# A change to a kernel

A Trainium2 kernel in raw Bass. Each change is traced through the code before it is run; then its result is given, and at the end why.

## The inputs

From the reference program:

~~~python
D_MODEL = 1024
BATCH = 1
SEQ = 128
DEPTH = 2
DEC_BATCH = 1
DEC_SEQ = 512
PAST_LEN = 128
GRID_W = 64
N_MIXERS = 2
N_DA = (DEPTH + 1) // 2
N_ML = DEPTH // 2
DA_HEADS = 8
DA_DK = 64
DA_DV = 2 * DA_DK
DA_QK = DA_HEADS * 2 * DA_DK
DA_V = DA_HEADS * DA_DV
ML_HEADS = 4
ML_DK = D_MODEL // 2 // ML_HEADS
ML_DV = D_MODEL // ML_HEADS
ML_QK = ML_HEADS * ML_DK
ML_V = ML_HEADS * ML_DV
ML_GATES = 2 * 2 * ML_HEADS
ML_IN = 2 * ML_QK + 2 * ML_V + ML_GATES
ML_CHUNK = 64
CONV_W = 3
D_FF = 2816
Q_BLOCK = 128
ROPE_THETA = 10000.0
ALPHA = (2 * DEPTH) ** 0.25
BETA = (8 * DEPTH) ** -0.25
EPS = 1e-5
kernel_name = 'hybrid_diffattn_mlstm_dit_step'
~~~

The reference program's inputs, by name, type and shape:

~~~text
x_prompt: float32 [1, 128, 1024]
x_sample: float32 [1, 512, 1024]
c: float32 [1, 1024]
cache_k: float32 [1, 1, 128, 8, 2, 64]
cache_v: float32 [1, 1, 128, 8, 128]
state_C: float32 [1, 1, 2, 4, 128, 256]
state_n: float32 [1, 1, 2, 4, 128]
state_m: float32 [1, 1, 2, 4]
c_ctx: float32 [1024]
ada_w: float32 [2, 1024, 6144]
ada_b: float32 [2, 6144]
ln_g: float32 [2, 2, 1024]
ln_b: float32 [2, 2, 1024]
da_w_qkv: float32 [1, 1024, 3072]
da_lam: float32 [1, 4, 64]
da_subln: float32 [1, 128]
da_w_o: float32 [1, 1024, 1024]
ml_w_in: float32 [1, 1024, 3088]
ml_conv_w: float32 [1, 3, 1024]
ml_conv_b: float32 [1, 1024]
ml_b_gate: float32 [1, 16]
ml_norm_w: float32 [1, 4, 256]
ml_w_out: float32 [1, 1024, 1024]
ffn_w_up: float32 [2, 1024, 5632]
ffn_conv_w: float32 [2, 3, 5632]
ffn_conv_b: float32 [2, 5632]
ffn_w_down: float32 [2, 2816, 1024]
~~~

## The kernel

This version passes the check below. Parts that the changes do not touch are left out, as marked.

~~~python
import math
from contextlib import ExitStack
import numpy as np
import concourse.bass as bass
from concourse import mybir
F32 = mybir.dt.float32
F32R = mybir.dt.float32r
ALU = mybir.AluOpType
ACT = mybir.ActivationFunctionType
AX = mybir.AxisListType
P = 128
D = 1024
# ... lines 13 to 16 left out
TP = CTX + LAT
HALF = TP // 2
DFF = 2816
GH = DFF // P // 2
WMAX = GH * P
DA_HEADS, DK = 8, 64
ML_HEADS, MDK, MDV = 4, 128, 256
# ... lines 24 to 47 left out
V_M0 = V_N0 + 2 * ML_HEADS
V_BG = V_M0 + 2 * ML_HEADS
# ... lines 50 to 53 left out
U_WO = U_QKV + 3 * DA_HEADS
U_FFN0 = U_WO + KT
U_MLIN = U_FFN0 + 2 * (2 * GH + KT)
U_MLOUT = U_MLIN + 6 * ML_HEADS
U_FFN1 = U_MLOUT + KT
U_END = U_FFN1 + 2 * (2 * GH + KT)
# ... lines 60 to 67 left out
PIECES = ((0, 0, L0, 0, 0), (0, L0, HALF, L0, 1), (1, 0, HALF, HALF, 1))
# ... lines 69 to 84 left out
def _ml_uses():
    order = [("a", 0), ("a", 1), ("g", 0)]
    for h in range(ML_HEADS):
# ... lines 88 to 96 left out
        if h + 1 < ML_HEADS:
            order.append(("a", 2 * h + 2))
    order += [("t", 5 * ML_HEADS - 1), ("c", ML_HEADS - 1), ("s", ML_HEADS - 1)]
    return {u: n for n, u in enumerate(order)}
MUSE = _ml_uses()
def _ml_unit(what, h):
    if what in "qk":
        return (0 if h == 0 else 6 * h - 2) + "qk".index(what)
    o = 4 if h < ML_HEADS - 1 else 2
    return 2 + 6 * h + (int(what[1]) if what[0] == "v" else o + int(what[1]))
ML_ORDER = [at for _, at in sorted((_ml_unit(what, h), 6 * h + c) for h in range(ML_HEADS)
                                   for c, what in enumerate(("q", "k", "v0", "v1", "o0", "o1")))]
GCOL = ((0, 4), (32, 12), (64, 0), (96, 8))
def hybrid_step(nc, a, o):
    ctx = ExitStack()
    with ctx:
# ... lines 113 to 122 left out
        whi = [sb(f"whi{k}", [P, WMAX], F32R) for k in range(2)]
# ... lines 124 to 134 left out
        nst = sb("nst", [P, 2, ML_HEADS])
# ... lines 136 to 138 left out
        rs = sb("rs", [P, 2, HALF])
# ... lines 140 to 182 left out
        with ExitStack() as s:
# ... lines 184 to 204 left out
            gq = sb("gq", [P, 16, 2, ML_HEADS], F32, s)
# ... lines 206 to 220 left out
        pj = [ps(f"pj{k}", [P, 2, 512]) for k in range(1)]
        with ExitStack() as s:
            pj.append(ps("pj1", [P, 2, 512], s))
# ... lines 224 to 237 left out
        with ExitStack() as s:
            mS = ps("mS", [P, 2, 512], s)
            mT = ps("mT", [P, 2, 512], s)
            mO = ps("mO", [P, 2, 512], s)
# ... lines 242 to 244 left out
        w_hi, w_lo = sem("w_hi"), sem("w_lo")
        part_used, part_hi, part_lo = sem("part_used"), sem("part_hi"), sem("part_lo")
# ... lines 247 to 261 left out
        sx_ready, mu_done, musq_ready, sq_ready, ss_ready, va_done, var_ready, rstd_ready, rstd_psum, xn_ready = (
            sem(n) for n in ("sx_ready", "mu_done", "musq_ready", "sq_ready", "ss_ready", "va_done", "var_ready", "rstd_ready",
                             "rstd_psum", "xn_ready"))
# ... lines 265 to 277 left out
        (wg_in, wg_clear, tri_in, wgh_ready, wg_ready, g_done, g_copied, ax_ready, ln_ready, lf_ready, a_ready, gm_ready, gx_ready,
         gq_ready, ab_ready, mt_full, mt_free, ms_done, ma_ready, mk_ready, me_ready, mat_hi, mo_full, mo_free,
         msq_ready, mrstd, mconv, msilu, mq_hi, ml_split, mc_hi, c0_in, c0_split, mv_full, mv_hi, mv_lo, c_out, mout_done, sig_ready) = (
            sem(n) for n in (
                "wg_in", "wg_clear", "tri_in", "wgh_ready", "wg_ready", "g_done", "g_copied", "ax_ready", "ln_ready", "lf_ready", "a_ready",
                "gm_ready", "gx_ready", "gq_ready", "ab_ready", "mt_full", "mt_free", "ms_done", "ma_ready", "mk_ready",
                "me_ready", "mat_hi", "mo_full", "mo_free", "msq_ready", "mrstd", "mconv", "msilu", "mq_hi",
# ... lines 285 to 292 left out
        def _(sp):
            sp.dma_start(vec[:, :], a["vecs"]).then_inc(vec_in, 16)
            sp.dma_start(ident[:, :], a["mats"][:, 0]).then_inc(const_in, 16)
            def load(src, pair, k, width, first=False):
                if not first:
                    sp.wait_ge(w_lo, 2 * pair + k - 1)
# ... lines 299 to 367 left out
            load_ffn(0, U_FFN0)
            sp.dma_start(wgf[:, :, :], a["w_gate"]).then_inc(wg_in, 16)
            sp.dma_start(trm[:, :, :], a["mats"][:, 4:6]).then_inc(tri_in, 16)
            for v, at in enumerate(ML_ORDER):
                load(a["w_mlin"][at], (U_MLIN + v) // 2, v % 2, D)
            load_run(a["w_mlout"], U_MLOUT, KT, D)
            load_ffn(1, U_FFN1)
# ... lines 375 to 383 left out
            sp.wait_ge(c_out, 32 * ML_HEADS)
        @block.gpsimd
        def _(pool):
            nc.gpsimd.memset(ones[:, :], 1.0)
            nc.gpsimd.memset(mean_w[:, :], 1.0 / D).then_inc(ones_ready, 1)
            def split_run(base, n, width):
                def body(i):
                    for k in range(2):
                        pool.wait_ge(w_hi, base + 2 * i + k + 1)
                        nc.gpsimd.tensor_tensor(wlo[k][:, 0:width], wraw[k][:, 0:width],
                                                whi[k][:, 0:width].bitcast(F32), ALU.subtract).then_inc(w_lo, 1)
                loop(pool, n // 2, body)
            def split_ffn(base, n, first):
                b = base + 2 * GH + KT
                for j in range(KT):
                    if j == 0:
                        pool.wait_ge(w_lo, base + first + 1)
# ... lines 401 to 407 left out
            def output_lo(src, h_inst, n, early):
# ... lines 409 to 414 left out
                nc.gpsimd.tensor_tensor(wlo[0][:, 0:CUT * P], wraw[0][:, 0:CUT * P], whi[0][:, 0:CUT * P].bitcast(F32),
# ... lines 416 to 419 left out
            def out_split(base, n, width, first):
                for i in range(first, KT):
# ... lines 422 to 424 left out
                    nc.gpsimd.tensor_tensor(wlo[k][:, c0:width], wraw[k][:, c0:width],
                                            whi[k][:, c0:width].bitcast(F32), ALU.subtract).then_inc(w_lo, 1)
# ... lines 427 to 446 left out
            def split_one(v, width):
                pool.wait_ge(w_hi, v + 1)
                nc.gpsimd.tensor_tensor(wlo[v % 2][:, 0:width], wraw[v % 2][:, 0:width],
                                        whi[v % 2][:, 0:width].bitcast(F32), ALU.subtract).then_inc(w_lo, 1)
# ... lines 451 to 457 left out
            out_split(U_WO, 0, D, 2)
            split_run(U_FFN0, 2, D)
            h_lo(2)
            split_ffn(U_FFN0, 1, 2)
            split_run(U_MLIN, 2, D)
            h_lo(3)
            for j in range(KT):
                split_one(U_MLIN + 2 + j, D)
                residual(j)
            split_run(U_MLIN + 2 + KT, 6 * ML_HEADS - KT, D)
            output_lo(O32m, 4, 1, CUT)
            out_split(U_MLOUT, 2, D, 2)
            split_run(U_FFN1, 2, D)
            h_lo(5)
            split_ffn(U_FFN1, 3, 2)
            pool.wait_ge(mur_ready, 1)
            for j in SIDE:
                x = X[:, j, :]
                nc.gpsimd.tensor_tensor(x, x, ss[:, :], ALU.subtract)
                pool.drain()
                if j == SIDE[0]:
                    pool.wait_ge(rstd_ready, 4)
                nc.gpsimd.tensor_tensor(x, x, rs[:, :, :].rearrange("p a b -> p (a b)"), ALU.mult).then_inc(side_ready, 1)
        @block.tensor
        def _(pe):
            mm = nc.tensor.matmul
            def tile(pair, k, ks, n_k=KT, src=None, pairs=1, read=None, spare=None, terms=(0, 1, 2), weights=None):
                v = 2 * pair + k
                hi, lo = src or (Hh, Hl)
                out = pj[k if pairs == 2 else 0]
                if weights:
                    pe.wait_ge(*weights)
                elif ks[0] == 0 and terms[0] == 0:
                    pe.wait_ge(w_lo, v + 1)
                if ks[0] == 0 and terms[0] == 0:
                    if read is None and (not isinstance(v, int) or v > 0):
                        read = (pj_copied, v)
                    if read:
                        pe.wait_ge(*read)
                for j in ks:
                    wh, wl = (w[:, j * P:(j + 1) * P] for w in spare or (whi[k], wlo[k]))
                    for n in terms:
                        w, x = ((wh, hi), (wl, hi), (wh, lo))[n]
                        for c in range(2):
                            last = mm(out[:, c, 0:HALF], w, x[:, j, c * HALF:(c + 1) * HALF],
                                      start=(j == 0 and n == 0), stop=(j == n_k - 1 and n == 2))
                if ks[-1] == n_k - 1 and terms[-1] == 2:
                    last.then_inc(tile_done, 1)
                return last
            FULL = range(KT)
            def first_pair(pair, ready, base, inst, js=FULL, reads=((), ())):
                for j in js:
                    pe.wait_ge(h_hi, KT * inst + j + 1)
                    for k in range(2):
                        tile(pair, k, [j], pairs=2, read=reads[k], terms=(0, 1))
                    pe.wait_ge(ready, base + j + 1)
                    for k in range(2):
                        tile(pair, k, [j], pairs=2, terms=(2,))
            def block(b, n, out, conds, bufs, landed, used, at):
                for kp in range(4):
                    u = at + kp
                    pe.wait_ge(landed[u % len(bufs)], 16 * (u // len(bufs) + 1))
                    for r in range(2):
                        g = 32 * ((2 * kp + r) % 4)
                        last = mm(out[g:g + 32, :], conds[:, 2 * kp + r, PAD - 2 * b:PAD - 2 * b + 32], bufs[u % len(bufs)][:, r, :],
                                  start=(b == 0 and kp < 2), stop=(b == n - 1 and kp >= 2))
                    last.then_inc(used, 1)
            def ada_block(n):
                k = 0 if n < 4 else 1
                block(n - 4 * k, 6 if k else 4, prow[k], conda, awr, aw_landed, aw_used, 4 * n)
            def ada_turn(k):
                pe.wait_ge(row_copied, k + 1)
                w = 12 if k else 8
                for q in range(4):
                    last = mm(pmod[k][:, q, 0:w], arow[:, q * P:(q + 1) * P], pick[:, 0:w], start=True, stop=True)
                last.then_inc(row_turned, 1)
            def ffn_block(n):
                block(n % RUN, RUN, pfrow, condf, fwr, fw_landed, fw_used, 4 * n)
            def ffn_turn(half):
                pe.wait_ge(frow_copied, half + 1)
# ... lines 538 to 543 stand in the diff
                    pe.wait_ge(rstd_psum, n)
                for c in range(2):
                    mm(st_mu[:, c, 0:HALF], mean_w[:, :], sx[:, c * HALF:(c + 1) * HALF], start=True, stop=False)
                pe.wait_ge(ss_ready, ADDS * (n + 1))
                for c in range(2):
                    mm(st_va[:, c, 0:HALF], mean_w[:, :], ss[:, c * HALF:(c + 1) * HALF], start=True, stop=False)
                pe.wait_ge(pj_added, 2 + KT * (RUNS[n] + 1))
                for c in range(2):
                    last = mm(st_mu[:, c, 0:HALF], mean_w[:, :], X[:, LAST, c * HALF:(c + 1) * HALF], start=False, stop=True)
                last.then_inc(mu_done, 1)
                pe.wait_ge(sq_ready, KT * (n + 1))
                for c in range(2):
                    last = mm(st_va[:, c, 0:HALF], mean_w[:, :], sqj[LAST % 2][:, c * HALF:(c + 1) * HALF], start=False, stop=True)
                last.then_inc(va_done, 1)
            def ffn(layer, base, h_inst):
                for half in range(2):
                    b = base + half * (2 * GH + KT)
                    def up(i, spare=None):
                        for k in range(2):
                            tile(b // 2 + i, k, FULL, pairs=2, read=(pj_copied, copied + 2 * i + k - 1), spare=None if k else spare)
                    copied, added = 3 * DA_HEADS + (2 * layer + half) * 2 * GH + layer * 6 * ML_HEADS, KT * (1 + 2 * layer + half + layer)
                    pe.wait_ge(pj_added, added + 2)
                    if half == 0:
                        first_pair(b // 2, h_ready, KT * h_inst, (0, 2, 3, 5)[h_inst])
                        up(1, (wnh, wnl))
                    else:
                        up(0)
                        up(1)
                    if layer:
                        with pe.Fori(2, GH) as i:
                            up(i)
                    else:
                        if half == 0:
                            pe.wait_ge(cond_padded, 2)
                        for i in range(2, 2 + RUN):
                            up(i)
                            ffn_block(RUN * half + i - 2)
                        up(9)
                        ffn_turn(half)
                        up(10)
                    def down(i):
                        for k in range(2):
                            tile((b + 2 * GH) // 2 + i, k, range(GH), GH, (Gh, Gl), pairs=2, read=(pj_added, added + 2 * i + k + 1))
                    d = (b + 2 * GH) // 2
                    for k, js in ((0, range(GH - 1)), (1, range(4)), (0, (GH - 1,)), (1, range(4, GH))):
                        for j in js:
                            pe.wait_ge(g_ready, GH * (2 * layer + half) + j + 1)
                            tile(d, k, [j], GH, (Gh, Gl), pairs=2, read=(pj_copied, copied + 2 * GH - 1 + k))
                    with pe.Fori(1, KT // 2) as i:
                        down(i)
            pe.wait_ge(ones_ready, 1)
            pe.wait_ge(cond_padded, 1)
            for n in range(4):
                ada_block(n)
            ada_turn(0)
            def qkv(v, ks):
                tile(v // 2, v % 2, ks)
            def scores(h, st):
                idx, par, i = 5 * h + st, h % 2, QT[st]
                if idx > 0:
                    pe.wait_ge(exp_ready, idx)
                if idx == 1:
                    pe.wait_ge(mods_ready, 1)
                if i == 4:
                    pe.wait_ge(qk_ready, 2 * h + 2)
                    spans = [(0, C0, C0 + CTX, 0), (640, C0, C0 + CTX, 1)]
                    q0 = C0
                else:
                    spans = [(512, L0 + 512, KW, 0), (0, L0, L0 + 512, 0), (1024, L0 + 384, KW, 1), (640, L0, L0 + 384, 1)]
                    q0 = L0 + i * P
                for at, k0, k1, m in spans:
                    r = slice(DK * m, DK * (m + 1))
                    if i < 4 and at == 640:
                        pe.wait_ge(sc_part, 4 * h + i + 1)
                    for n, (q, kk) in enumerate(((Qh, Kh), (Qh, Kl), (Ql, Kh))):
                        last = mm(psS[:, at:at + k1 - k0], q[par][r, q0:q0 + P], kk[par][r, k0:k1],
                                  start=(n == 0), stop=(n == 2))
                    if i < 4 and at == 512:
                        last.then_inc(sc_part, 1)
                last.then_inc(sc_done, 1)
# ... lines 624 to 634 left out
            def values_ctx(h):
# ... lines 636 to 639 left out
                for n, (v_, t_) in enumerate(((Vh, Aph), (Vh, Apl), (Vl, Aph))):
                    last = mm(psO[:, 0:CTX], v_[par][:, 5, :], t_[:, :], start=(n == 0), stop=(n == 2))
                last.then_inc(o_full, 1)
            def values_lat(h):
# ... lines 644 to 646 left out
                for c in range(5):
                    for n, (v_, t_) in enumerate(((Vh, Ah), (Vh, Al), (Vl, Ah))):
                        last = mm(psO[:, :], v_[par][:, c, :], t_[:, c, :], start=(c == 0 and n == 0),
                                  stop=(c == 4 and n == 2))
                last.then_inc(o_full, 1)
            def rms(h):
                pe.wait_ge(osq_ready, h + 1)
                t_wait(USE["r", h])
                for c in range(2):
                    last = mm(psT[:, c, 0:HALF], ones[:, :], ss[:, c * HALF:(c + 1) * HALF], start=True, stop=True)
# ... lines 657 to 680 left out
                if prev:
                    values_lat(h - 1)
                scores(h, 1)
                turn_v(h)
                if nxt:
                    qkv(k, [2, 3, 4])
                turn(h, 0)
                if nxt:
                    qkv(k, [5, 6])
                if last:
                    wo([0, 1])
                scores(h, 2)
                if nxt:
                    qkv(k, [7])
                turn(h, 1)
                values_ctx(h)
                if nxt:
                    qkv(v, [0, 1, 2, 3])
                if last:
                    wo([2, 3])
                scores(h, 3)
                if nxt:
                    qkv(v, [4])
                turn(h, 2)
                if nxt:
                    qkv(v, [5, 6, 7])
                if last:
                    wo([4])
                scores(h, 4)
                if nxt2:
                    qkv(q2, [0])
                turn(h, 3)
                if last:
                    wo([5]).then_inc(part_used, 1)
                if nxt2:
                    qkv(q2, [1, 2, 3])
                if prev:
                    rms(h - 1)
                if nxt2:
                    qkv(q2, [4, 5, 6])
            first_pair(0, h_ready, 0, 0)
            ada_block(4)
            ada_block(5)
            qkv(2, [0, 1, 2, 3])
            ada_block(6)
            qkv(2, [4, 5, 6, 7])
            qkv(3, [0, 1])
            ada_block(7)
            qkv(3, [2, 3])
            ada_block(8)
            qkv(3, [4, 5])
            ada_block(9)
            qkv(3, [6])
            ada_turn(1)
            for h in range(DA_HEADS):
                head(h)
            def out_unit(k, ks):
                if k:
                    pe.wait_ge(exp_ready, 5 * DA_HEADS)
                for j in ks:
                    pe.wait_ge(h_hi, KT + j + 1)
                    tile(U_WO // 2, k, [j], pairs=2, read=(pj_added, 2), terms=(0, 1))
                    pe.wait_ge(o_ready, j + 1)
                    tile(U_WO // 2, k, [j], pairs=2, terms=(2,))
            out_unit(1, [0])
            turn(DA_HEADS - 1, 4)
            out_unit(1, [1, 2])
            values_lat(DA_HEADS - 1)
            out_unit(1, [3, 4])
            rms(DA_HEADS - 1)
            out_unit(0, [6])
            out_unit(1, [5, 6])
            def project_rest(base, n, added):
                v = base // 2 + 1
                tile(v, 0, range(CUT), pairs=2, read=(pj_added, added + 3), weights=(part_lo, n + 1))
                tile(v, 0, range(CUT, KT), pairs=2, weights=(w_lo, base + 3))
                tile(v, 1, FULL, pairs=2, read=(pj_added, added + 4))
                with pe.Fori(2, KT // 2) as i:
                    for k in range(2):
                        tile(base // 2 + i, k, FULL, pairs=2, read=(pj_added, added + 2 * i + k + 1))
# ... lines 761 to 768 stand in the diff
                if MUSE[use] > 0:
                    pe.wait_ge(mt_free, MUSE[use])
            def unit(what, h, ks, terms=(0, 1, 2)):
                v = U_MLIN + _ml_unit(what, h)
                tile(v // 2, v % 2, ks, read=(pj_copied, MCOP + _ml_unit(what, h)), terms=terms)
            def gates(j, terms):
                for n in terms:
                    x, w = ((Hh, wgh), (Hh, wgl), (Hl, wgh))[n]
                    for c in range(2):
                        last = mm(mS[0:GROWS, c, 0:HALF], w[:, j, :], x[:, j, c * HALF:(c + 1) * HALF],
                                  start=(j == 0 and n == 0), stop=(j == KT - 1 and n == 2))
                return last
            def rows(h, d):
                pe.wait_ge(a_ready, 1)
                m_wait(("a", 2 * h + d))
                r = slice(32 * d, 32 * d + ML_HEADS)
                pick_h = ident[r, 32 * d + h:32 * d + h + 1].to_broadcast([ML_HEADS, P])
                mm(flatT[:, 0:LAT], pick_h, Ar[r, L0:L0 + LAT], start=True, stop=True)
                mm(flatT[:, LAT:LAT + P], pick_h, Ar[r, C0:C0 + CTX], start=True, stop=True).then_inc(mt_full, 1)
            def gate_tables():
                pe.wait_ge(gx_ready, 1)
                m_wait(("g", 0))
                for q, t in enumerate((3, 4, 5)):
                    for i in range(5):
                        c = L0 + i * P if i < 4 else C0
                        at = 64 * (5 * q + i)
                        nc.tensor.transpose(flatT[:, at:at + GR], gr[t][:, c:c + P], ident[0:GR, 0:GR])
                nc.tensor.transpose(flatT[:, 64 * G_WS:64 * G_WS + GR], gr[1][:, C0:C0 + CTX], ident[0:GR, 0:GR]).then_inc(mt_full, 1)
            def m_scores(h, st):
                i = QT[st]
                if st == 0:
                    pe.wait_ge(mk_ready, h + 1)
                if h + st > 0:
                    pe.wait_ge(ma_ready, 5 * h + st)
                q0 = C0 if i == 4 else L0 + i * P
                spans = [(C0, C0 + CTX)] if i == 4 else [(L0, L0 + LAT), (L0 + LAT, L0 + LAT + P + 2)]
                for bank, (k0, k1) in enumerate(spans):
                    for n, (q, kk) in enumerate(((mQh, mKh), (mQh, mKl), (mQl, mKh))):
                        last = mm(mS[:, bank, 0:k1 - k0], q[:, q0:q0 + P], kk[:, k0:k1], start=(n == 0), stop=(n == 2))
                last.then_inc(ms_done, 1)
            def m_turn(h, st):
                pe.wait_ge(ma_ready, 5 * h + st + 1)
                m_wait(("t", 5 * h + st))
                for c in range(1 if st == 0 else 6):
                    last = nc.tensor.transpose(flatT[:, c * P:(c + 1) * P], mA[:, c * P:(c + 1) * P], ident[:, :])
                last.then_inc(mt_full, 1)
            def m_turn_v(h, w):
                pe.wait_ge(pj_copied, MCOP + _ml_unit(f"v{w}", h) + 1)
                if w:
                    pe.wait_ge(mv_lo, 2 * h + 1)
                elif h > 0:
                    pe.wait_ge(mo_free, 3 * h)
                v = (h32 if h else hOt)[w]
                for c in range(5):
                    col = L0 + c * P if c < 4 else C0
                    last = nc.tensor.transpose(flatO[:, c * P:(c + 1) * P], v[:, col:col + P], ident[:, :])
                last.then_inc(mv_full, 1)
            def m_turn_k(h):
                m_wait(("k", h))
                nc.tensor.transpose(flatT[:, 0:P], h32[1][:, C0:C0 + CTX], ident[:, :]).then_inc(mt_full, 1)
            def m_values(h, part):
                pe.wait_ge(mt_free, MUSE["t", 5 * h + 2 * part] + 1)
                if part == 0:
                    pe.wait_ge(mv_lo, 2 * h + 2)
                if part == 1:
                    pe.wait_ge(c0_split, h + 1)
                if h + part > 0:
                    pe.wait_ge(mo_free, 3 * h + part)
                for w in range(2):
                    dv = slice(w * P, (w + 1) * P)
                    if part == 0:
                        terms = [(mVh[:, 4, dv], mVl[:, 4, dv], mAph[:, :], mApl[:, :])]
                    else:
                        terms = [(mVh[:, c, dv], mVl[:, c, dv], mAh[:, c, :], mAl[:, c, :]) for c in range(4)]
                        terms += [(mCh[:, d, dv], mCl[:, d, dv], mAh[:, 4 + d, :], mAl[:, 4 + d, :]) for d in range(2)]
                    for c, (vh, vl, th, tl) in enumerate(terms):
                        for n, (v_, t_) in enumerate(((vh, th), (vh, tl), (vl, th))):
                            last = mm(mO[:, w, 0:P if part == 0 else 2 * P], v_, t_, start=(c == 0 and n == 0),
                                      stop=(c == len(terms) - 1 and n == 2))
                last.then_inc(mo_full, 1)
            def m_states(h):
                pe.wait_ge(mt_free, MUSE["k", h] + 1)
                m_wait(("n", h))
                for d in range(2):
                    last = mm(mT[:, d, 0:MDV + 2], kw[:, d, :], vc[:, :], start=True, stop=True)
                last.then_inc(mt_full, 1)
            def m_mean(h):
                pe.wait_ge(mo_free, 3 * h + 3)
                m_wait(("c", h))
                for c in range(2):
                    for w in range(2):
                        last = mm(mT[:, c, 0:HALF], ones[:, :], hO[:, w, c * HALF:(c + 1) * HALF], start=(w == 0), stop=(w == 1))
                last.then_inc(mt_full, 1)
            def m_square_sum(h):
                pe.wait_ge(msq_ready, h + 1)
                m_wait(("s", h))
                for c in range(2):
                    for w, sq in enumerate((ss[:, c * HALF:(c + 1) * HALF], rs[:, c, :])):
                        last = mm(mT[:, c, 0:HALF], ones[:, :], sq, start=(w == 0), stop=(w == 1))
                last.then_inc(mt_full, 1)
            def m_head(h):
                prev, last = h > 0, h + 1 == ML_HEADS
                def out(k, ks):
                    for j in ks:
                        pe.wait_ge(o_ready, KT + j + 1)
                        done = tile(U_MLOUT // 2, k, [j], pairs=2, read=(pj_copied, MCOP + 6 * ML_HEADS))
                    return done
                def early(w, ks):
                    unit(f"o{w}" if last else "qk"[w], h if last else h + 1, ks)
                if prev:
                    unit("v0", h, range(0, 5))
                    rows(h, 1)
                    unit("v0", h, range(5, 8))
                    m_scores(h, 0)
                    m_turn(h - 1, 4)
                    unit("v1", h, range(0, 3))
                    m_turn_k(h)
                    unit("v1", h, range(3, 8))
                    m_values(h - 1, 2)
                    m_scores(h, 1)
                    m_turn(h, 0)
                    early(0, range(0, 3))
                    m_turn_v(h, 0)
                    m_mean(h - 1)
                    early(0, range(3, 8))
# ... lines 894 to 899 stand in the diff
                    unit("v1", h, range(4, 8))
                    m_turn_v(h, 0)
                    gate_tables()
                    m_scores(h, 0)
                    early(0, range(0, 2))
                    m_turn_k(h)
                    early(0, range(2, 4))
                    m_turn_v(h, 1)
                    m_scores(h, 1)
                    m_turn(h, 0)
                    early(0, range(4, 8))
                m_scores(h, 2)
                m_turn(h, 1)
                early(1, range(0, 3))
                if prev:
                    m_square_sum(h - 1)
                m_values(h, 0)
                early(1, range(3, 5))
                m_states(h)
                early(1, range(5, 8))
                m_scores(h, 3)
                m_turn(h, 2)
                if last:
                    m_values(h, 1)
                    out(0, range(0, 2))
                    m_scores(h, 4)
                    m_turn(h, 3)
                    out(0, range(2, CUT)).then_inc(part_used, 1)
                    m_turn(h, 4)
                    out(1, range(0, 2))
                    m_values(h, 2)
# ... lines 931 to 936 stand in the diff
                    m_values(h, 1)
                    unit("o0", h, range(4, 8))
                    m_scores(h, 4)
                    m_turn(h, 3)
                    unit("o1", h, FULL)
                    rows(h + 1, 0)
            pe.wait_ge(wg_ready, 1)
            pe.wait_ge(pj_added, 2 + 3 * KT)
            for j in range(KT):
                pe.wait_ge(h_hi, KT * 3 + j + 1)
                gates(j, (0, 1))
                unit("q", 0, [j], (0, 1))
                pe.wait_ge(h_ready, KT * 2 + j + 1)
                g_last = gates(j, (2,))
                if j == KT - 1:
                    g_last.then_inc(g_done, 1)
                unit("q", 0, [j], (2,))
            unit("k", 0, FULL)
            for h in range(ML_HEADS):
# ... lines 956 to 961 stand in the diff
        def _(act):
            fn = nc.scalar.activation
            def split(pair, k, width=D, guard=True):
                act.wait_ge(w_landed[k], 16 * (pair + 1))
                if guard:
                    act.wait_ge(tile_done, 2 * pair + k - 1)
                nc.scalar.copy(whi[k][:, 0:width], wraw[k][:, 0:width]).then_inc(w_hi, 1)
            def evac(pair, k, dst, pairs=1):
                act.wait_ge(tile_done, 2 * pair + k + 1)
                nc.scalar.copy(dst.rearrange("p (a b) -> p a b", a=2), pj[k if pairs == 2 else 0][:, :, 0:HALF]
                               ).then_inc(pj_copied, 1)
            def h_build(inst, n):
                for j in range(KT):
                    act.wait_ge(xn_ready, KT * n + j + 1)
                    if j >= 2:
                        act.wait_ge(h_ready, KT * (n + 1) + j - 1)
                    for t0, t1, m in SPANS:
                        fn(h32[j % 2][:, t0:t1], X[:, j, t0:t1], ACT.Identity, scale=la[:, j, m:m + 1], bias=lb[:, j, m:m + 1])
                    act.drain()
                    nc.scalar.copy(Hh[:, j, :], h32[j % 2][:, :]).then_inc(h_hi, 1)
            def square(n, j):
                act.wait_ge(pj_added, 2 + KT * RUNS[n] + j + 1)
                if j >= 2:
                    act.wait_ge(ss_ready, ADDS * n + max(1, j - 2))
                fn(sqj[j % 2][:, :], X[:, j, :], ACT.Square).then_inc(sq_ready, 1)
            def layer_norm(n):
                nc.scalar.preload_act_table_set("natural_log_exp_and_others")
                act.wait_ge(mu_done, n + 1)
                fn(rs[:, :, :], st_mu[:, :, 0:HALF], ACT.Square).then_inc(musq_ready, 1)
                act.wait_ge(var_ready, n + 1)
                fn(rs[:, :, :].rearrange("p a b -> p (a b)"), sx[:, 0:TP], ACT.Ln)
                act.drain()
                fn(rs[:, :, :], rs[:, :, :], ACT.Exp, scale=-0.5).then_inc(rstd_ready, 1)
                act.drain()
                nc.scalar.copy(st_va[:, :, 0:HALF], rs[:, :, :]).then_inc(rstd_psum, 1)
            def part_split(base, n):
                act.wait_ge(w_landed[0], 16 * (base // 2 + 2))
                act.wait_ge(part_used, n + 1)
                nc.scalar.copy(whi[0][:, 0:CUT * P], wraw[0][:, 0:CUT * P]).then_inc(part_hi, 1)
            def acc_tiles(base, n, width, last_width, parted=False):
                for j in range(KT):
                    if parted and j == 0:
                        act.wait_ge(tile_done, base + 1)
                        nc.scalar.copy(whi[0][:, CUT * P:D], wraw[0][:, CUT * P:D]).then_inc(w_hi, 1)
                    elif j < KT - 2:
                        split(base // 2 + j // 2 + 1, j % 2, width)
                    elif last_width:
                        split(base // 2 + KT // 2, j % 2, last_width)
                    square(n, j)
            def out_tiles(base, width=D, last_width=D):
                def body(i):
                    for k in range(2):
                        split(base // 2 + i + 1, k, width)
                loop(act, KT // 2 - 1, body)
                if last_width:
                    for k in range(2):
                        split(base // 2 + KT // 2, k, last_width)
            def ffn(layer, base, last=False):
                for half in range(2):
                    b = base + half * (2 * GH + KT)
                    cnt = (2 * layer + half) * GH
                    def body(i, width=D):
                        if half == 0 and isinstance(i, int) and i == 0:
                            act.wait_ge(w_hi, b + 3)
                        if not isinstance(i, int) or cnt + i > 0:
                            act.wait_ge(conv_ready, 2 * cnt + 2 * i)
                        evac(b // 2 + i, 0, fus[0][:, :], pairs=2)
                        if half or not isinstance(i, int) or i > 0:
                            split(b // 2 + i + 1, 0, width)
                        evac(b // 2 + i, 1, fus[1][:, :], pairs=2)
                        split(b // 2 + i + 1, 1, width)
                        act.wait_ge(conv_ready, 2 * cnt + 2 * i + 1)
                        fn(fsg[:, :], fcv[0][:, :], ACT.Silu).then_inc(silu_ready, 1)
                        act.wait_ge(prod_ready, cnt + i + 1)
                        g = Gh[:, bass.ds(i, 1), :].rearrange("p a t -> p (a t)") if not isinstance(i, int) else Gh[:, i, :]
                        nc.scalar.copy(g, fpr[:, :]).then_inc(g_hi, 1)
                    body(0)
                    with act.Fori(1, GH - 1) as i:
                        body(i)
                    body(GH - 1, WMAX)
# ... lines 1042 to 1123 left out
            def rms(h):
                act.wait_ge(t_full, USE["r", h] + 1)
                fn(rs[:, :, :], psT[:, :, 0:HALF], ACT.Ln, scale=1.0 / P, bias=EPS).then_inc(t_free, 1)
# ... lines 1127 to 1198 left out
            ffn(0, U_FFN0, last=False)
# ... lines 1200 to 1207 left out
            fn(gr[0], mS[0:GR, :, 0:HALF], ACT.Identity, bias=gbias[0:GR, :])
            fn(gr[1], mS[64:64 + GR, :, 0:HALF], ACT.Identity, bias=gbias[64:64 + GR, :]).then_inc(g_copied, 1)
# ... lines 1210 to 1212 left out
            def mevac(what, h, dst):
                v = U_MLIN + _ml_unit(what, h)
# ... lines 1215 to 1244 left out
            def m_out(h, part):
# ... lines 1246 to 1249 left out
                nc.scalar.copy(hO[:, :, at:at + w], mO[:, :, 0:w]).then_inc(mo_free, 1)
# ... lines 1251 to 1258 left out
            def m_k_hi(h):
                n0 = vec[:, V_N0:V_N0 + 2 * ML_HEADS].rearrange("p (d h) -> p d h", d=2)[:, :, h]
# ... lines 1261 to 1263 left out
            def m_v_hi(h, w):
                act.wait_ge(mv_full, 2 * h + w + 1)
                t = mO[:, :, :].rearrange("p a b -> p (a b)")[:, 0:5 * P].rearrange("p (c q) -> p c q", c=5)
# ... lines 1267 to 1285 left out
            def m_rstd(h):
                act.wait_ge(mt_full, MUSE["s", h] + 1)
                fn(rs[:, :, :], mT[:, :, 0:HALF], ACT.Ln, scale=1.0 / MDV, bias=EPS).then_inc(mt_free, 1)
                act.drain()
                fn(rs[:, :, :], rs[:, :, :], ACT.Exp, scale=-0.5).then_inc(mrstd, 1)
# ... lines 1291 to 1294 left out
            def m_head(h):
                prev, last = h > 0, h + 1 == ML_HEADS
# ... lines 1297 to 1341 left out
                if last:
                    act.wait_ge(tile_done, U_MLOUT)
# ... lines 1344 to 1389 left out
            for h in range(ML_HEADS):
                m_head(h)
            part_split(U_MLOUT, 1)
            output_hi(O32m, mout_done, range(6, 8), per=2)
            act.wait_ge(c_out, 32 * ML_HEADS)
            acc_tiles(U_MLOUT, 2, D, D, parted=True)
            layer_norm(2)
            h_build(5, 2)
            ffn(1, U_FFN1, last=True)
# ... lines 1399 to 1406 left out
        def _(dve):
# ... lines 1408 to 1454 left out
            def gated(base, gate, acc):
# ... lines 1456 to 1458 left out
                def tile(j, k):
                    dve.wait_ge(tile_done, base + j + 1)
                    for bank, c0, c1, at, m in PIECES:
                        x = X[:, bass.ds(j, 1), at:at + c1 - c0].rearrange("p a t -> p (a t)")
                        gt = mods[:, bass.ds(gate + j, 1), m]
                        last = stt(out=x, in0=pj[k][:, bank, c0:c1], scalar=gt, in1=x, op0=ALU.mult, op1=ALU.add)
# ... lines 1465 to 1478 left out
            def layer_norm(n):
# ... lines 1480 to 1482 left out
                stt(out=sx2, in0=rs[:, :, :], scalar=-1.0, in1=st_va[:, :, 0:HALF], op0=ALU.mult, op1=ALU.add)
                dve.drain()
                ts(sx[:, 0:TP], sx[:, 0:TP], 0.0, EPS, ALU.max, ALU.add).then_inc(var_ready, 1)
                if n == 3:
                    nc.vector.tensor_copy(ss[:, :].rearrange("p (a b) -> p a b", a=2), st_mu[:, :, 0:HALF]).then_inc(mur_ready, 1)
                tiles = KT if n < 3 else SIDE[0]
                for j in range(tiles + LEAD):
                    if j == LEAD:
                        dve.wait_ge(rstd_psum, n + 1)
                    if j >= LEAD:
                        x = X[:, j - LEAD, :].rearrange("p (a b) -> p a b", a=2)
                        tt(x, x, st_va[:, :, 0:HALF], ALU.mult).then_inc(xn_ready, 1)
                    if j < tiles:
                        x = X[:, j, :].rearrange("p (a b) -> p a b", a=2)
                        tt(x, x, st_mu[:, :, 0:HALF], ALU.subtract)
# ... lines 1498 to 1508 left out
            def ffn(layer, base):
# ... lines 1510 to 1513 left out
                tt(wnl[:, :], wraw[0][:, 0:D], wnh[:, :].bitcast(F32), ALU.subtract).then_inc(w_lo, 1)
                for half in range(2):
# ... lines 1516 to 1519 left out
                    copied = 3 * DA_HEADS + layer * 6 * ML_HEADS + 2 * cnt
# ... lines 1521 to 1683 left out
            ffn(0, U_FFN0)
            def gate_columns():
# ... lines 1686 to 1693 left out
                for d in range(2):
                    r, c = 32 * d, V_M0 + ML_HEADS * d
# ... lines 1696 to 1755 left out
            def gate_tables():
                dve.wait_ge(mt_full, MUSE["g", 0] + 1)
                t = flat.rearrange("p (s d c) -> p s d c", s=16, d=2)
                nc.vector.tensor_copy(gq[:, :, :, :], t[:, :, :, 0:ML_HEADS]).then_inc(mt_free, 1)
# ... lines 1760 to 1827 left out
            def m_k_lo(h):
                n0 = vec[:, V_N0:V_N0 + 2 * ML_HEADS].rearrange("p (d h) -> p d h", d=2)[:, :, h]
# ... lines 1830 to 1832 left out
            def m_v_lo(h, w):
                dve.wait_ge(mv_hi, 2 * h + w + 1)
                t = mO[:, :, :].rearrange("p a b -> p (a b)")[:, 0:5 * P].rearrange("p (c q) -> p c q", c=5)
# ... lines 1836 to 1844 left out
            def m_centre(h):
                dve.wait_ge(mt_full, MUSE["c", h] + 1)
                for w in range(2):
                    x = hO[:, w, :].rearrange("p (a b) -> p a b", a=2)
                    last = stt(out=x, in0=mT[:, :, 0:HALF], scalar=-1.0 / MDV, in1=x, op0=ALU.mult, op1=ALU.add)
                last.then_inc(mt_free, 1)
            def m_final(h):
                gate = h32t if h + 1 == ML_HEADS else sig
                dve.wait_ge(mrstd, h + 1)
# ... lines 1854 to 1861 left out
            def m_head(h):
                prev, last = h > 0, h + 1 == ML_HEADS
# ... lines 1864 to 1902 left out
            for h in range(ML_HEADS):
                m_head(h)
            m_turned(ML_HEADS - 1, 4)
            m_centre(ML_HEADS - 1)
            m_final(ML_HEADS - 1)
            dve.wait_ge(x_ready, 2 * KT)
            coefficients((1, 0), mod(1, 3), mod(1, 4))
            gated(U_MLOUT, NMOD + 2 * KT, True)
            layer_norm(2)
            dve.wait_ge(c_out, 32 * ML_HEADS)
            ffn(1, U_FFN1)
# ... lines 1914 to 1938 left out
def _layout(x):
# ... lines 1940 to 1957 left out
    mlin = [t for h in range(ML_HEADS) for t in (h, ML_HEADS + h, 8 + 2 * h, 9 + 2 * h, 16 + 2 * h, 17 + 2 * h)]
# ... lines 1959 to 1975 left out
_OUTS = {"yT": (P, KT, TP), "cache_kT": (DA_HEADS, P, CTX), "cache_vT": (DA_HEADS, P, CTX),
         "state_C": (2 * ML_HEADS, P, MDV), "state_n": (P, 2 * ML_HEADS), "state_m": (2 * ML_HEADS,)}
def kernel(**inputs):
# ... lines 1979 to 1987 left out
    return (np.ascontiguousarray(y[None, C0:C0 + CTX]), np.ascontiguousarray(y[None, L0:L0 + LAT]),
            np.ascontiguousarray(r["out_cache_kT"].transpose(2, 0, 1)).reshape(1, 1, CTX, DA_HEADS, 2, DK),
            np.ascontiguousarray(r["out_cache_vT"].transpose(2, 0, 1)).reshape(1, 1, CTX, DA_HEADS, 2 * DK),
            r["out_state_C"].reshape(1, 1, 2, ML_HEADS, MDK, MDV), np.ascontiguousarray(r["out_state_n"].T).reshape(1, 1, 2, ML_HEADS, MDK),
            r["out_state_m"].reshape(1, 1, 2, ML_HEADS))
~~~

## The check

Each version is built for the chip and then run in the instruction-level simulator with its race detector on. The run must end, and the outputs must be finite and agree with the reference within bounds. A version can fail by a data race, a semaphore race, a deadlock, NaN or inf, wrong values, a read of memory that it has not written, or a refusal by the build. The simulator fills memory that was never written with NaN and refuses most reads of bytes that still belong to an earlier tile.

## Change 1, to the kernel above

~~~diff
--- before.py
+++ after.py
@@ -538,6 +538,16 @@
                 for q in range(4):
                     last = mm(pfmod[:, q, :], frow[:, q * P:(q + 1) * P], pick[:, :], start=True, stop=True)
                 last.then_inc(frow_turned, 1)
+            def keep_busy(out, v, n):
+                pe.wait_ge(w_lo, v + 1)
+                for c in range(n):
+                    mm(out[:, c % 2, 0:HALF], whi[v % 2][:, 0:P], whi[v % 2][:, 0:HALF], start=True, stop=True)
+            def busy_norm(n, v):
+                keep_busy(pj[0], v, 10)
+                pe.wait_ge(var_ready, n + 1)
+                keep_busy(pj[0], v, 13)
+                pe.wait_ge(rstd_psum, n + 1)
+                keep_busy(pj[0], v, 8)
             def layer_norm_stats(n):
                 pe.wait_ge(sx_ready, LAST * (n + 1))
                 if n:
@@ -761,8 +771,10 @@
             first_pair(U_WO // 2, o_ready, 0, 1, js=(7,))
             project_rest(U_WO, 0, 0)
             layer_norm_stats(0)
+            busy_norm(0, U_FFN0)
             ffn(0, U_FFN0, 1)
             layer_norm_stats(1)
+            busy_norm(1, U_MLIN)
             flatT = mT[:, :, :].rearrange("p a b -> p (a b)")
             flatO = mO[:, :, :].rearrange("p a b -> p (a b)")
             def m_wait(use):
@@ -894,6 +906,7 @@
                     m_turn_v(h, 1)
                 else:
                     unit("v0", h, FULL)
+                    keep_busy(mO, U_MLIN + 3, 16)
                     rows(h, 0)
                     unit("v1", h, range(0, 4))
                     rows(h, 1)
@@ -931,6 +944,9 @@
                     m_mean(h)
                     out(1, range(2, 6))
                     m_square_sum(h)
+                    keep_busy(mO, U_MLOUT, 8)
+                    pe.wait_ge(mrstd, ML_HEADS)
+                    keep_busy(mO, U_MLOUT, 14)
                     first_pair(U_MLOUT // 2, o_ready, KT, 4, js=(6, 7))
                 else:
                     unit("o0", h, range(0, 4))
@@ -956,6 +972,7 @@
                 m_head(h)
             project_rest(U_MLOUT, 1, 3 * KT)
             layer_norm_stats(2)
+            busy_norm(2, U_FFN1)
             ffn(1, U_FFN1, 3)
             layer_norm_stats(3)
         @block.scalar
~~~

### Trace

1. Inventory of hunks.
   - New helpers. `keep_busy(out, v, n)` waits `w_lo >= v+1` and issues `n` matmuls. They read `whi[v%2][:,0:P]` (stationary) and `whi[v%2][:,0:HALF]` (moving), write `out[:, c%2, 0:HALF]`, and increment nothing. `busy_norm(n, v)` calls it on `pj[0]` with 10, 13 and 8 matmuls, with waits on `var_ready` and `rstd_psum` between.
   - `busy_norm(0, U_FFN0)` and `busy_norm(1, U_MLIN)` follow `layer_norm_stats`.
   - `keep_busy(mO, U_MLIN+3, 16)` in mLSTM head 0, between `unit("v0")` and `rows(h, 0)`.
   - In the last mLSTM head, `keep_busy(mO, U_MLOUT, 8)`, a wait `mrstd >= 4`, and `keep_busy(mO, U_MLOUT, 14)`, all before `first_pair(U_MLOUT // 2, ..., js=(6, 7))`.
   - `busy_norm(2, U_FFN1)` before the second FFN.

2. Legality. `whi` is `[P, 1408]` F32R in SBUF. The stationary operand is 128 columns. With CTX 128 and LAT 512 taken from the input shapes, HALF is 320, so one output is 1280 bytes, inside one 2 KiB bank. Each matmul has start and stop set, so each is a complete group. It clears the bits of its own bank, which matters only if an open group lives there. Both operands have one dtype and the same partitions. The instruction is legal.

3. Helper in `busy_norm(0, U_FFN0)`. The constants come from the unit table: U_WO = 24 if U_QKV is 0 (the first pair is pair 0), U_FFN0 = 32, U_MLIN = 92, U_MLOUT = 116, U_FFN1 = 124. Can ScalarE replace `whi[0]` while it is read? The contents of unit 32 are replaced by unit 34, whose `split` waits `tile_done >= 2*17+0-1 = 33`, that is, tile 32 done. Tile 32 follows the dummies on TensorE. The Trainium skill's TensorE page states that matmuls start and complete in program order, so that increment also covers the dummies. The write before them is covered by `w_lo >= 33`: GpSimd's subtraction of unit 32 waited for `w_hi >= 33`. Closed by the guard.

4. Output `pj[0]` in the same place. Is a VectorE read of project tiles outstanding? `layer_norm_stats` waits `pj_added >= 2 + KT*(RUNS[n]+1)`, after the last gated tile, and no group in `pj[0]` is open. The dummies then only precede `first_pair`, whose first matmul has start set. `st_mu` and `st_va` must be live beside both `pj` tensors, which adds to eight banks, so they are not `pj[0]`. No clash here.

5. Can the new waits hang? `var_ready` is incremented by VectorE after `musq_ready` and the statistics. `rstd_psum` is incremented by ScalarE after `rstd_ready`. Their visible producers need `mu_done` and `va_done`, both issued earlier on TensorE. For `w_lo >= 33`, GpSimd runs `split_run(U_FFN0, 2, D)` before `h_lo(2)`, so it does not need the norm. `busy_norm(1, 92)` and `busy_norm(2, 124)` have the same order: `split_run(U_MLIN, 2, D)` before `h_lo(3)`, and `split_run(U_FFN1, 2, D)` before `h_lo(5)`. These do not block on TensorE's later work.

6. `keep_busy(mO, U_MLIN+3, 16)` waits `w_lo >= 96` and reads `whi[1]`, which holds unit 95 (v1 of head 0). The unit replacing it is 97, guarded by a tile_done count that includes tile 95, issued after the dummies. The new wait comes before `rows(h, 0)`, where formerly v1's wait came after it. Whether ScalarE's split of unit 95 stands behind a wait for that row broadcast is in the left-out lines, so it stays undecided. `mO` has had no mLSTM use yet. Its possible overlap with the released statistics banks is covered for `st_va` by the `h_ready` waits of units q and gates, which follow the normalised X.

7. Last head. Which buffer is read? U_MLOUT = 116 is even, so `whi[0][:,0:128]` and `whi[0][:,0:320]`. Who next writes `whi[0]`? Here the replacement is not whole and not guarded by tile_done: `part_split(base, n)` does `act.wait_ge(w_landed[0], 16*(base//2+2))`, `act.wait_ge(part_used, n+1)`, then `nc.scalar.copy(whi[0][:, 0:CUT*P], wraw[0][:, 0:CUT*P])`. ScalarE runs `part_split(U_MLOUT, 1)` right after its head loop.

8. Values. CUT is 6: the first product gives `part_used` at chunk 5, and the last head's `first_pair` completes chunks 6 and 7. So the early write covers columns 0 to 767, and the dummies read columns 0 to 319 of them. The overlap is full.

9. When may that write run? `part_used >= 2` is reached at `out(0, range(2, CUT)).then_inc(part_used, 1)`, which TensorE issues before `m_turn(h, 4)`, `out(1, ...)`, `m_values(h, 2)`, `m_mean`, `m_square_sum` and hence all 22 dummies. `w_landed[0] >= 16*60 = 960` is met by the load of unit 118. That load waits `w_lo >= 2*59+0-1 = 117`, which GpSimd signals after unit 116's low part. Neither condition follows the dummies.

10. Does anything else order them? The dummies increment nothing. Between them and the next TensorE increment of `tile_done` stands `first_pair(..., js=(6, 7))`, which needs `h_hi` from `output_hi(O32m, ...)`, and ScalarE issues that after `part_split`. So `part_split` cannot be waiting for it. On the TensorE side, `w_lo >= 117` is an old value, and `part_hi` or `part_lo` is not waited for either.

11. Does the `mrstd` wait separate them? It makes the race tighter. `mrstd` reaches 4 when ScalarE ends the last head's Exp. After its head loop ScalarE goes on to `part_split`, while TensorE is released to 14 matmuls reading the same columns. Nothing printed holds the copy behind those reads. Before the change this was safe because chunks 0 to 5 of unit 116 were finished at `part_used`, and the remaining `first_pair` reads only columns 768 and up.

12. Output of that hunk, `mO`. `m_mean(h)` waits `mo_free >= 3h+3 = 12`, so ScalarE's copies out of `mO` are done. The bank side is clean. The dummy results are never read, so output values would likely stay right. The fault is the unordered access.

13. Weighing. The hunks at the norms close by the `tile_done` guard. The head 0 hunk has one undecidable wait order, with no printed sign of a cycle. The last-head hunk reads `whi[0][:,0:320]` after `part_used` has handed those columns to ScalarE, with no edge to `part_split`'s write on any schedule. The forecast is that the race detector stops on `whi[0]`, between TensorE's reads and ScalarE's copy.

Verdict before the run: it fails with a data race (chance of passing: 4 in 100).

### Result

The version failed with a data race.

~~~text
RaceCondition: Single-core race (core 0)
WRITE(whi0) without proper synchronization with prior op READ(whi0) which is PE instruction #7722, but this WRITE is only synchronized with PE instructions through #7714.
Prior Instruction I-9367 :  PE Matmult out=[dt.float32@mO_set+512:[[1024, 128], [1, 320]]] in=[dt.float32r@whi0_set:[[1408, 128], [1, 320]], dt.float32r@whi0_set:[[1408, 128], [1, 128]]] start_tensor_calc=True stop_tensor_calc=True tile_size=(128, 128) tile_position=(0, 0) 
Current Instruction I-12508 : ACT TensorCopy wait:S[part_used]>=2 out=[dt.float32r@whi0_set:[[1408, 128], [1, 768]]] in=[dt.float32@wraw0_set:[[1408, 128], [1, 768]]]  update:S[part_hi]++1
~~~

## Trying a fix

Steps 7 to 11 found it: I-9367 reads `whi0` columns 0 to 319, and I-12508 writes 768 after `part_used>=2`, ordered only through PE #7714, before #7722. The dummies need a buffer still owned by TensorE: unit 117 in `whi[1]`, whose replacement waits for `tile_done >= 118`.

~~~diff
--- before.py
+++ after.py
@@ -945,7 +945,7 @@
                     out(1, range(2, 6))
                     m_square_sum(h)
-                    keep_busy(mO, U_MLOUT, 8)
+                    keep_busy(mO, U_MLOUT + 1, 8)
                     pe.wait_ge(mrstd, ML_HEADS)
-                    keep_busy(mO, U_MLOUT, 14)
+                    keep_busy(mO, U_MLOUT + 1, 14)
                     first_pair(U_MLOUT // 2, o_ready, KT, 4, js=(6, 7))
                 else:
~~~

`out(1, range(0, 2))` already waits for `w_lo >= 118`, so the new count cannot block. Unit 119 enters `whi[1]` through `split(59, 1)`, which waits for tile 117, finished by `first_pair` after all 22 dummies. The open group of unit 117 is in `pj[1]`, not `mO`. The remaining risk is `busy_norm(2, U_FFN1)` and left-out writers, which the first race may have hidden; its printed guards match those of the first norm. Chance of passing: 88 in 100.

The patched version passed the check.

The run confirms that `whi[1]` closes the race and that every added call passes together; no call was tested alone, and the patched version was not run on a chip. The patch cures the fault: all 22 matmuls stay and no wait gains an edge. It gives up nothing of the change. That `mO` and `pj[1]` lie apart rests on left-out allocation lines, but `m_values(h, 2)` already wrote `mO` while unit 117's group was open.

## Why change 1 failed

The rule is the message's: a write must be ordered after earlier reads. The original kernel was safe because its remaining reads of unit 116 were chunks 6 and 7, columns 768 up. The Trainium skill's TensorE page says matmuls complete in program order, so the patched reads are covered by tile 117's increment. The reads and the copy would be unordered on a chip too, but by the printed code no output could change by it: the added products are never read, and the real tile reads only columns that the copy leaves alone. A chip was not run.

The trace in hindsight. The forecast was right. Steps 7 to 10 decided it. The message's 768 columns confirm "CUT is 6", whose definition is left out.

Step 3 is false in "The contents of unit 32 are replaced by unit 34": `up(1, (wnh, wnl))` takes unit 34 from the spare pair, and `body(0)` skips the split for k = 0 when half is 0. Unit 36 is next into `whi[0]`, waiting `tile_done` >= 35, so by the printed code the place still closes. The patched version keeps this call and `busy_norm(2, U_FFN1)`, and its pass agrees with that.

Step 4's eight banks, and step 6's `st_va` overlap and split guard, rested on left-out lines. The patched version keeps the head 0 call and `busy_norm(1, U_MLIN)`, which settles step 6's doubt about a hang.

To carry over. When added filler matmuls read a weight buffer that is released in parts, check that they read only columns not yet released, or are issued before the partial-release increment, or that a later increment which the next writer awaits covers them.
